# A change to a kernel

A Trainium2 kernel in raw Bass. Each change is traced through the code before it is run; then its result is given, and at the end why.

## The inputs

From the reference program:

~~~python
D_MODEL = 1024
BATCH = 1
SEQ = 128
DEPTH = 2
DEC_BATCH = 1
DEC_SEQ = 128
PAST_LEN = 128
GRID_W = 64
N_MIXERS = 2
N_MLA = (DEPTH + 1) // 2
N_HGRN = DEPTH // 2
N_DENSE = (DEPTH + 1) // 2
N_MOE = DEPTH // 2
N_MOD = 6
EPS = 1e-6
MLA_HEADS = 16
QK_NOPE = 64
QK_ROPE = 32
V_HEAD = 64
Q_LORA = 512
KV_LORA = 256
ROPE_AXIS = QK_ROPE // 2
ROPE_THETA = 10000.0
Q_BLOCK = 128
HG_EXPAND = 128
HG_HEADS = D_MODEL // HG_EXPAND
HG_DK = HG_EXPAND
HG_DV = D_MODEL // HG_HEADS
CHUNK = 16
D_FF = 2816
N_EXPERTS = 8
TOP_K = 2
E_FF = 3584
kernel_name = 'hybrid_mla_hgrn2_diffusion_step'
F32 = jnp.float32
_drawn_inputs = setup_inputs
def setup_inputs(seed: int = 0) -> dict:
    key = jax.random.key(seed)
    ks = iter(jax.random.split(key, 48))
    D = D_MODEL
    def nrm(shape, scale=1.0):
        return jax.random.normal(next(ks), shape, F32) * scale
    def gain(shape):
        return 1.0 + nrm(shape, 0.02)
    return {
        'x_prompt': nrm((BATCH, SEQ, D)),
        'x_sample': nrm((DEC_BATCH, DEC_SEQ, D)),
        'cache_ckv': nrm((DEC_BATCH, N_MLA, PAST_LEN, KV_LORA)),
        'cache_krope': nrm((DEC_BATCH, N_MLA, PAST_LEN, QK_ROPE)),
        'state_hgrn': nrm((DEC_BATCH, N_HGRN, 2, HG_HEADS, HG_DK, HG_DV), 0.5),
        'c': nrm((DEC_BATCH, D)),
        'c_ctx': nrm((D,)),
        'w_ada': nrm((DEPTH, D, N_MOD * D), 0.5 * D ** -0.5),
        'b_ada': nrm((DEPTH, N_MOD * D), 0.02),
        'norm_mix': gain((DEPTH, D)),
        'norm_ffn': gain((DEPTH, D)),
        'mla_w_dq': nrm((N_MLA, D, Q_LORA), D ** -0.5),
        'mla_q_norm': gain((N_MLA, Q_LORA)),
        'mla_w_uq': nrm((N_MLA, Q_LORA, MLA_HEADS, QK_NOPE + QK_ROPE), Q_LORA ** -0.5),
        'mla_w_dkv': nrm((N_MLA, D, KV_LORA + QK_ROPE), D ** -0.5),
        'mla_kv_norm': gain((N_MLA, KV_LORA)),
        'mla_w_uk': nrm((N_MLA, KV_LORA, MLA_HEADS, QK_NOPE), KV_LORA ** -0.5),
        'mla_w_uv': nrm((N_MLA, KV_LORA, MLA_HEADS, V_HEAD), KV_LORA ** -0.5),
        'mla_w_o': nrm((N_MLA, MLA_HEADS, V_HEAD, D), (MLA_HEADS * V_HEAD) ** -0.5),
        'hg_w_q': nrm((N_HGRN, D, D), D ** -0.5),
        'hg_w_f': nrm((N_HGRN, 2, D, D), D ** -0.5),
        'hg_w_i': nrm((N_HGRN, D, D), D ** -0.5),
        'hg_w_g': nrm((N_HGRN, D, D), D ** -0.5),
        'hg_lb_logits': nrm((N_HGRN, 2, D)),
        'hg_o_norm': gain((N_HGRN, HG_DV)),
        'hg_w_o': nrm((N_HGRN, D, D), D ** -0.5),
        'ffn_w1': nrm((N_DENSE, D, D_FF), D ** -0.5),
        'ffn_w3': nrm((N_DENSE, D, D_FF), D ** -0.5),
        'ffn_w2': nrm((N_DENSE, D_FF, D), D_FF ** -0.5),
        'moe_router': nrm((N_MOE, D, N_EXPERTS), D ** -0.5),
        'moe_w1': nrm((N_MOE, N_EXPERTS, D, E_FF), D ** -0.5),
        'moe_w3': nrm((N_MOE, N_EXPERTS, D, E_FF), D ** -0.5),
        'moe_w2': nrm((N_MOE, N_EXPERTS, E_FF, D), E_FF ** -0.5),
        'final_norm': gain((D,)),
    }
def setup_inputs(seed=0):
    import zlib
    import numpy as np
    out = dict(_drawn_inputs(seed))
    spreads = {}
    factors = {'cache_krope': 3.223,
     'state_hgrn': 3.553,
     'norm_mix': 2.792,
     'norm_ffn': 4.72,
     'mla_q_norm': 8.0,
     'mla_kv_norm': 3.062,
     'hg_o_norm': 20.589,
     'final_norm': 8.108}
    for name, (base, spread) in spreads.items():
        noise = np.random.default_rng([zlib.crc32(name.encode()), seed]).standard_normal(out[name].shape)
        drawn = base * np.exp(spread * noise) if base else spread * noise
        out[name] = __import__('jax').numpy.asarray(drawn.astype(out[name].dtype))
    for name, factor in factors.items():
        out[name] = (out[name] * factor).astype(out[name].dtype)
    return out
~~~

## The kernel

This version passes the check below. Parts that the changes do not touch are left out, as marked.

~~~python
from contextlib import ExitStack
import numpy as np
import concourse.bass as bass
from concourse import mybir
F32 = mybir.dt.float32
F32R = mybir.dt.float32r
I32 = mybir.dt.int32
U32 = mybir.dt.uint32
ALU = mybir.AluOpType
ACT = mybir.ActivationFunctionType
AX = mybir.AxisListType
P = 128
D = 1024
DC = D // P
G = 2
T = G * P
# ... lines 17 to 20 left out
HEADS, NOPE, ROPE, VD = 16, 64, 32, 64
QK = NOPE + ROPE
QL, KVL = 512, 256
KEYS = 3 * P
SCALE = float(QK) ** -0.5
GRID_W = 64
ROPE_AXIS = ROPE // 2
# ... lines 28 to 31 left out
HQ = 4
D_FF = 2816
E_FF = 3584
NE = 8
FB = 512
SLOT = 4096
RING = 7
# ... lines 39 to 42 left out
RAW = 6
# ... lines 44 to 56 left out
def constants():
    c = np.zeros((P, N_CONST), np.float32)
    s = np.arange(P)[:, None]
    t = np.arange(P)[None, :]
# ... lines 61 to 63 left out
    def put(name, a):
        lo, hi = _CONST[name]
        c[:a.shape[0], lo:hi] = a
    put("ident", np.eye(P))
    put("within_f", (same & (s <= t)) * 1.0 - (same & (s <= mid_f)) * 1.0)
    put("within_b", (same & (s >= t)) * 1.0 - (same & (s >= mid_b)) * 1.0)
    j = np.arange(NCH)[None, :] * CHUNK
# ... lines 71 to 74 left out
    key = np.arange(2 * P)[None, :] % P
    query = CHUNK * (NCH // 2 * (np.arange(2 * P)[None, :] // P) + s // 32) + s % 32
# ... lines 77 to 79 left out
    put("iota", np.broadcast_to(t, (P, P)))
    rot = np.zeros((QK, QK))
    half = ROPE_AXIS // 2
    for a in range(2):
        for i in range(half):
            lo = NOPE + a * ROPE_AXIS + i
            rot[lo + half, lo] = -1.0
            rot[lo, lo + half] = 1.0
    put("rot", rot)
    tok = np.arange(P)
    inv = (np.float32(THETA) ** (-np.arange(0, ROPE_AXIS, 2, dtype=np.float32) / np.float32(ROPE_AXIS))).astype(np.float32)
    ar = (tok // GRID_W).astype(np.float32)[:, None] * inv
    ac = (tok % GRID_W).astype(np.float32)[:, None] * inv
    ang = np.concatenate([ar, ar, ac, ac], axis=1).astype(np.float32)
    for name, f in (("cos", np.cos), ("sin", np.sin)):
        lo, hi = _CONST[name]
        c[NOPE:QK, lo:hi] = f(ang).T
    return c
def hybrid_step(nc, a, out):
    with ExitStack() as ctx:
        def sb(name, shape, dt=F32):
            return ctx.enter_context(nc.sbuf_tensor(name, shape, dt))
        def sem(name):
# ... lines 103 to 111 stand in the diff
        ones = sb("ones", [P, P])
        cols_a = sb("cols_a", [P, P])
        cols_b = sb("cols_b", [P, ROWS_B])
        cond = sb("cond", [P, DC, G])
        mod = sb("mod", [P, 2, MC, G])
        amp = sb("amp", [P, 2, 2, DC, G])
        rstd = sb("rstd", [P, T])
        eps = sb("eps", [P, 1])
        def cut(lo, shape):
            n = int(np.prod(shape))
            assert lo + n <= ARENA, (lo, n)
            v = arena[:, lo:lo + n]
            if len(shape) == 2:
                v = v.rearrange("p (a b) -> p a b", a=shape[0])
            if len(shape) == 3:
                v = v.rearrange("p (a b c) -> p a b c", a=shape[0], b=shape[1])
            return v, lo + n
        x_rows, o = cut(0, (G, D))
# ... lines 130 to 132 left out
        qT, o = cut(0, (HEADS, T))
        kT, o = cut(o, (HEADS, KEYS))
        v_tok, o = cut(o, (3, D))
# ... lines 136 to 141 left out
        assert o <= oT_end
        ckvT, o = cut(oT_end, (KVL // P, KEYS))
        prob, o = cut(o, (2, KEYS))
        probT, o = cut(o, (2, KEYS))
        smax, o = cut(o, (HEADS, G))
# ... lines 147 to 155 stand in the diff
        i_tok, o = cut(o, (G, D))
        rqT, o = cut(o, (HH, T))
        state, o = cut(o, (2, HQ * P))
# ... lines 159 to 165 stand in the diff
            v = loan[:, lo:lo + int(np.prod(shape))].rearrange("p (a b) -> p a b", a=shape[0])
            lo += int(np.prod(shape))
            assert lo <= 3 * SLOT
            return v
        q_in = borrow((2, HQ * P + CHUNK))
        k_in = borrow((2, HQ * P))
        edge = borrow((2, HQ * P))
        gm = borrow((2, HQ * NCH))
        decay = borrow((2, HQ * NCH * NCH))
        k_out = borrow((HQ, NCH * P))
# ... lines 176 to 184 stand in the diff
        heT_lo, lo = rounded_tensor("tokens_low", lo, (DC, P))
        hidT_hi, lo = rounded_tensor("hidden_high", lo, (2, EFB))
        hidT_lo, lo = rounded_tensor("hidden_low", lo, (2, EFB))
        h_tok, o = cut(lo - RING * SLOT, (G, D))
        y_e, o = cut(o, (D,))
# ... lines 190 to 194 left out
        acc = hT[:, :, :].rearrange("p a b -> p (a b)")
# ... lines 196 to 207 left out
        idx = sb("idx", [P, G, NE], U32)
        over = sb("over", [1, 2], I32)
        y_rows = h_tok
        psum = ctx.enter_context(nc.psum_tensor("banks", [P, 8, 512], F32))
        bank = [psum[:, i, :] for i in range(8)]
# ... lines 213 to 221 left out
        landed = [sem(f"weights_landed{i}") for i in range(RING)]
# ... lines 223 to 244 left out
        h_scaled, h_ready = sem("mixer_input_scaled"), sem("mixer_input_ready")
# ... lines 246 to 256 left out
        neg_ready = sem("negated_max_ready")
        exp_done = sem("exp_done")
        prob_ready = sem("probs_ready")
        pt_ready, pt_taken = sem("probsT_ready"), sem("probsT_taken")
# ... lines 261 to 267 stand in the diff
        fr_ready = sem("front_ready")
        gm_done, diff_done = sem("mids_copied"), sem("diff_done")
        eq_done, ek_done, edge_exp, decay_done = (sem("eq_done"), sem("ek_done"), sem("edge_exp"),
                                                  sem("decay_done"))
# ... lines 272 to 297 left out
        def kmaj(w, cols):
            return w[:, cols].rearrange("(k p) n -> p k n", p=P)
        blocks = []
        def add(name, src):
            assert src.shape[1] * src.shape[2] <= SLOT
            blocks.append((name, src))
        NA = N_MOD * D // 512
        NA_FIRST = 4
        def add_ada(layer, first, end):
            for j in range(first, end):
                add(("ada", layer, j), kmaj(a["w_ada"][layer], slice(512 * j, 512 * j + 512)))
        add_ada(0, 0, NA_FIRST)
        add(("dq",), kmaj(a["mla_w_dq"][0], slice(0, QL)))
        add(("dkv",), kmaj(a["mla_w_dkv"][0], slice(0, KVL + ROPE)))
        uq = a["mla_w_uq"][0].rearrange("c h d -> c (h d)")
        for j in range(2):
            add(("uq", j), kmaj(uq, slice(8 * QK * j, 8 * QK * (j + 1))))
        add(("uk",), kmaj(a["mla_w_uk"][0].rearrange("c h d -> c (h d)"), slice(0, HEADS * NOPE)))
        add(("uv",), kmaj(a["mla_w_uv"][0].rearrange("c h d -> c (h d)"), slice(0, HEADS * VD)))
        add_ada(0, NA_FIRST, NA)
        for j in range(2):
            add(("wo", j), kmaj(a["mla_w_o"][0].rearrange("h v d -> (h v) d"), slice(512 * j, 512 * j + 512)))
        ffn_blocks = [(lo, min(FB, D_FF - lo)) for lo in range(0, D_FF, FB)]
        for b, (lo, n) in enumerate(ffn_blocks):
            add(("w1", b), kmaj(a["ffn_w1"][0], slice(lo, lo + n)))
            add(("w3", b), kmaj(a["ffn_w3"][0], slice(lo, lo + n)))
            add(("w2", b), a["ffn_w2"][0][lo:lo + n, :].rearrange("(k p) n -> p k n", p=P))
            add_ada(1, 2 * b, 2 * b + 2)
        assert 2 * len(ffn_blocks) == NA
        for n in range(2):
            for j in range(2):
                add(("f", n, j), kmaj(a["hg_w_f"][0, n], slice(512 * j, 512 * j + 512)))
        for w, name in (("hg_w_i", "i"), ("hg_w_q", "q"), ("hg_w_g", "g"), ("hg_w_o", "o")):
            for j in range(2):
                add((name, j), kmaj(a[w][0], slice(512 * j, 512 * j + 512)))
        N0 = len(blocks)
        number = {b[0]: n for n, b in enumerate(blocks)}
        def spent(n):
            kind, *at = blocks[n][0]
            if kind == "ada":
                return ada_ready, NA * at[0] + at[1] + 1
            if kind == "f":
# ... lines 340 to 346 stand in the diff
                    "i": (iq_ready, 2 * j + 2), "q": (iq_ready, 2 * j + 6), "g": (g_ready, 2 * j + 2),
                    "o": (wo_ready, 2 * j + 6)}[kind]
        AHEAD = 2
        assert NPC % RAW == 0 and NPC % PARTS == 0
        def landings(p):
            return sum(16 if i % 3 == 2 else 32 for i in range(p % RAW, p + 1, RAW))
        TURN_LANDINGS = [sum(16 if i % 3 == 2 else 32 for i in range(r, NPC, RAW)) for r in range(RAW)]
        def count_at(it, each, value):
            return it * each + value
# ... lines 356 to 366 stand in the diff
            return ada_rows_ffn if layer else ada_rows_start if j < NA_FIRST else ada_rows_mla
        def ffn_ada_steps(f):
            if f == D_FF // P - 1:
                return range(NA - 2, NA + 1)
# ... lines 371 to 375 left out
        def _(sp):
            sp.wait_ge(consts_in, 16)
            sp.wait_ge(rows_in, 16 * 11)
            for n, (name, src) in enumerate(blocks):
                if n >= RING:
                    sp.wait_ge(*spent(n - RING))
                sp.dma_start(slot(n, src.shape[1], src.shape[2]), src).then_inc(landed[n % RING], 16)
            def load_piece(p, e):
                dst = raw[:, p % RAW, :]
                b, part = p % NPC // 3, p % 3
                if part < 2:
                    rows = slice(D // 2 * part, D // 2 * (part + 1))
                    dst = dst.rearrange("p (k w n) -> p k w n", k=DC // 2, w=2)
                    for w, name in enumerate(("moe_w1", "moe_w3")):
                        src = a[name][0, bass.ds(e, 1), rows, EFB * b:EFB * (b + 1)]
                        sp.dma_start(dst[:, :, w, :], src.rearrange("e (k p) n -> p (e k) n", p=P)).then_inc(piece_landed[p % RAW], 16)
                else:
                    src = a["moe_w2"][0, bass.ds(e, 1), EFB * b:EFB * (b + 1), :]
                    sp.dma_start(dst.rearrange("p (k n) -> p k n", k=EFB // P),
# ... lines 395 to 440 left out
        def _(pe):
            def mm(o_, l, r, start, stop):
                return pe.matmul(o_, lhsT=l, rhs=r, start=start, stop=stop, skip_group_check=True)
            def chunk_product(dst, w, cols, rhs, kc, norm=None):
                for k in range(kc):
                    if norm is not None:
# ... lines 447 to 452 stand in the diff
                        pe.wait_ge(nsq, SQUARES_BEFORE[i] + 1)
                    elif k % 2 == 0:
                        pe.wait_ge(nsq, SQUARES_BEFORE[i] + k // 2 + 1)
                    last = mm(bank[7][:, 0:T], ones[:, :], src[:, k, :], k == 0, k == kc - 1)
# ... lines 457 to 466 left out
            def ada_products(layer, j):
                w = have(pe, ("ada", layer, j))
                for k in range(DC):
                    q = k % 4
                    last = mm(ada_bank[layer][0][P // 4 * q:P // 4 * q + G, :], cond[:, k, :], w[:, k, :], k < 4, k >= DC - 4)
                last.then_inc(ada_ready, 1)
            def ada_turn(layer, j):
                pe.wait_ge(ada_copied, NA * layer + j + 1)
                if NA * layer + j:
                    pe.wait_ge(ada_mod, NA * layer + j)
                for m in range(4):
                    last = mm(ada_bank[layer][1][:, P * m:P * m + P], ada_rows(layer, j)[:, P * m:P * m + P], con("pick"), True, True)
                last.then_inc(ada_cols, 1)
            def ada_step(layer, s, first, end):
                if s > first:
                    ada_turn(layer, s - 1)
                if s < end:
                    ada_products(layer, s)
            pe.wait_ge(sets, 3)
            norm_sums(0, DC, hT)
# ... lines 487 to 490 left out
            w = have(pe, ("dq",))
            for j in range(2):
                for m in range(2):
                    last = chunk_product(bank[j][:, T * m:T * m + T], w, slice(P * (2 * j + m), P * (2 * j + m) + P), hT, DC,
                                         norm=0 if j == m == 0 else None)
                last.then_inc(cq_ready, 1)
            w = have(pe, ("dkv",))
            for m in range(2):
                last = chunk_product(bank[2][:, T * m:T * m + T], w, slice(P * m, P * m + P), hT, DC)
            last.then_inc(cq_ready, 1)
            last = chunk_product(bank[3][0:QK, 0:T], w, slice(KVL - NOPE, KVL + ROPE), hT, DC)
# ... lines 502 to 532 left out
            for j in range(6):
                t, half = j // 2, j % 2
# ... lines 535 to 541 left out
            for j in range(5):
                if j < 4:
                    pe.wait_ge(uv_taken, 6)
                    src = qT[0:QK, 4 * j:4 * j + 4, P:T]
                    dst = bank[j][0:QK, :].rearrange("p (a b) -> p a b", a=4)
                else:
                    pe.wait_ge(rot_taken, 1)
                    src = kT[0:QK, 0, P:T]
                    dst = bank[0][0:QK, 0:P]
                mm(dst, con("rot", QK), src, True, True).then_inc(rot_ready, 1)
# ... lines 552 to 555 left out
            for i in range(HEADS + 3):
                if i < HEADS:
# ... lines 558 to 564 left out
                    mm(bank[h % 2][:, 0:P], qT[0:QK, h, 0:P], kT[0:QK, h, 0:P], True, True)
                    mm(bank[h % 2][:, P:KEYS], qT[0:QK, h, P:T], kT[0:QK, h, P:KEYS], True, True).then_inc(sc_ready, 1)
                if 2 <= i < HEADS + 2:
# ... lines 568 to 574 left out
                if i >= 3:
# ... lines 576 to 580 left out
                    r = slice(VD * (h % 2), VD * (h % 2) + VD)
                    mm(ob[r, 0:P], v_tok[:, 0, VD * h:VD * h + VD], probT[:, h % 2, 0:P], True, True)
                    for t in (1, 2):
                        last = mm(ob[r, P:T], v_tok[:, t, VD * h:VD * h + VD], probT[:, h % 2, P * t:P * t + P], t == 1, t == 2)
# ... lines 585 to 587 left out
            def out_projection(turn, names, rhs):
                for j in range(4):
                    if j % 2 == 0:
                        w = have(pe, names[j // 2])
                    for m in range(2):
                        c = (2 * j + m) % 4
                        last = chunk_product(bank[j][:, T * m:T * m + T], w, slice(P * c, P * c + P), rhs, DC)
                    last.then_inc(wo_ready, 1)
            pe.wait_ge(ao_taken, HEADS // 2)
            out_projection(0, [("wo", 0), ("wo", 1)], oT)
# ... lines 598 to 619 stand in the diff
                for s in ffn_ada_steps(f):
                    if s == 0:
                        pe.wait_ge(ada_clear, 2)
                    ada_step(1, s, 0, NA)
            ffn_out(nf - 1)
            pe.wait_ge(x_new, 8)
            norm_sums(4, DC, hT)
            for j in range(8):
                b, g = j // 2, j % 2
                w = have(pe, ("f", b // 2, b % 2))
# ... lines 630 to 633 left out
                for k in range(DC):
                    if j == 0:
                        pe.wait_ge(h_ready, 2 * DC + k + 1)
                    last = mm(bank[j % 4][:, :], hT[:, k, P * g:P * g + P], w[:, k, :], k == 0, k == DC - 1)
                last.then_inc(z_ready, 1)
            for j in range(4):
                half, g = j // 2, j % 2
                w = have(pe, ("i", half))
                pe.wait_ge(z_taken, j + 5)
                for k in range(DC):
                    last = mm(bank[j][:, :], hT[:, k, P * g:P * g + P], w[:, k, :], k == 0, k == DC - 1)
                last.then_inc(iq_ready, 1)
            for j in range(4):
                w = have(pe, ("q", j // 2))
                pe.wait_ge(i_taken, j + 1)
                for m in range(2):
                    c = (2 * j + m) % 4
                    last = chunk_product(bank[j][:, T * m:T * m + T], w, slice(P * c, P * c + P), hT, DC)
                last.then_inc(iq_ready, 1)
            def front(b):
# ... lines 654 to 664 left out
                for h in range(HQ):
                    cols = slice(D * n + P * (HQ * hq + h), D * n + P * (HQ * hq + h) + P)
                    lo = _CONST["within_" + way][0]
                    mm(bank[h // 2][:, (P + NCH) * (h % 2):(P + NCH) * (h % 2 + 1)], l_tok[:, g, cols],
                       cst[:, lo:lo + P + NCH], True, True)
                    last = pe.transpose(bank[2][:, P * h:P * h + P], k_tok[:, g, cols], ident)
                if g == 0:
                    cols = slice(D * n + P * HQ * hq, D * n + P * HQ * (hq + 1))
                    last = mm(bank[3][:, :], con("to_end_" + way), l_tok[:, g, cols], True, True)
                last.then_inc(fr_ready, 1)
            def scores(b):
                pe.wait_ge(qin_done, b + 1)
                for h in range(HQ):
# ... lines 678 to 680 left out
                    for c in range(NCH):
                        r = 32 * (c % 4)
                        at = 2 * P * (h % 2) + P * (c // 4)
# ... lines 684 to 693 left out
            def outputs(b):
# ... lines 695 to 706 left out
                else:
                    if b:
                        pe.wait_ge(st_taken, b)
                    for h in range(HQ):
                        hh = HQ * hq + h
                        last = mm(bank[7][:, P * h:P * h + P], edge[:, b % 2, P * h:P * h + P], i_tok[:, g, P * hh:P * hh + P], True, True)
# ... lines 713 to 722 left out
            for j in range(4):
                w = have(pe, ("g", j // 2))
                for m in range(2):
                    c = (2 * j + m) % 4
                    last = chunk_product(bank[j][:, T * m:T * m + T], w, slice(P * c, P * c + P), hT, DC)
# ... lines 728 to 730 left out
            for j in range(4):
                last = mm(bank[j][:, :], ones[:, :], o_sq[:, 2 * j:2 * j + 2, :].rearrange("p a b -> p (a b)"), True, True)
# ... lines 733 to 735 left out
            norm_sums(6, DC, hT)
            for j in range(4):
                g, q = j // 2, j % 2
                for m in range(4):
                    pe.wait_ge(h_ready, 3 * DC + 4 * q + m + 1)
                    last = pe.transpose(bank[j][:, P * m:P * m + P], hT[:, 4 * q + m, P * g:P * g + P], ident)
                last.then_inc(htT, 1)
            pe.wait_ge(router_in, 16)
            for g in range(G):
                for k in range(DC):
                    last = mm(bank[7][:, NE * g:NE * g + NE], hT[:, k, P * g:P * g + P], router[:, k, :], k == 0, k == DC - 1)
            last.then_inc(lg_ready, 1)
            pe.wait_ge(chosen_ready, 1)
            mm(bank[7][:, 32:40], con("to_end_b"), chosen[:, 0, :], True, True)
            mm(bank[7][:, 40:48], con("to_end_b"), chosen[:, 1, :], True, False)
            mm(bank[7][:, 40:48], ones[:, :], chosen[:, 0, :], False, True)
            mm(bank[7][:, 48:56], ones[:, :], chosen[:, 0, :], True, False)
            mm(bank[7][:, 48:56], ones[:, :], chosen[:, 1, :], False, True).then_inc(rank_ready, 1)
            pe.wait_ge(plan_ready, 1)
            pe.wait_ge(ht_taken, 4)
            def gather(it1):
                pe.wait_ge(sel_ready, it1)
                for half in range(2):
                    for m in range(4):
                        c = 4 * half + m
# ... lines 761 to 770 stand in the diff
                    pe.wait_ge(split, count_at(it, NPC, p + 1))
                    for k in range(DC // 2):
                        c = DC // 2 * half + k
                        w = [t[:, p % PARTS, 2 * EFB * k:2 * EFB * (k + 1)] for t in (parts_hi, parts_lo)]
                        last = products(bank[b % 2], (heT_hi[:, c, :], heT_lo[:, c, :]), w, c == 0, c == DC - 1)
# ... lines 776 to 783 left out
                def down(b):
# ... lines 785 to 787 left out
                    for m in range(2):
                        x = [t[:, b % 2, P * m:P * m + P] for t in (hidT_hi, hidT_lo)]
                        for half in range(2):
                            at = D * m + 512 * half
                            w = [t[:, p % PARTS, at:at + 512] for t in (parts_hi, parts_lo)]
                            last = products(bank[2 + half], x, w, b == 0 and m == 0, b == EB - 1 and m == 1)
# ... lines 794 to 815 left out
                for j in range(4):
                    if j == 3:
                        pe.wait_ge(acc_added, count_at(it, 4, 2))
                    for m in range(2):
                        c = 2 * j + m
                        last = mm(scatter_bank(j)[:, T * m:T * m + T], y_e[:, P * c:P * c + P], wselT, True, True)
# ... lines 822 to 830 left out
            norm_sums(7, DC, hT)
            for j in range(8):
# ... lines 833 to 836 left out
                for m in range(2):
                    last = pe.transpose(bank[j % 4][:, P * m:P * m + P], hT[:, 2 * q + m, P * g:P * g + P], ident)
                last.then_inc(yT_ready, 1)
        @block.scalar
        def _(act):
# ... lines 842 to 845 left out
                act.wait_ge(act_chain, count[0])
            def squares(i, dst, src):
                act.activation(dst, src, ACT.Square).then_inc(nsq, 1)
            def x_squares(ready, before):
# ... lines 850 to 856 stand in the diff
                    for g in range(G):
# ... lines 858 to 863 stand in the diff
            act.dma_start(cst[:, :], a["constants"]).then_inc(consts_in, 16)
            for g, name in enumerate(("x_prompt", "x_sample")):
                act.dma_start(x_rows[:, g, :], a[name][0]).then_inc(rows_in, 16)
            act.dma_start(rows_a[0:R_NMIX, :], a["b_ada"].rearrange("l (r p) -> (l r) p", p=P)).then_inc(rows_in, 16)
            act.dma_start(rows_a[R_NMIX:R_NFFN, :], a["norm_mix"].rearrange("l (r p) -> (l r) p", p=P)).then_inc(rows_in, 16)
            act.dma_start(rows_a[R_NFFN:P, :], a["norm_ffn"].rearrange("l (r p) -> (l r) p", p=P)).then_inc(rows_in, 16)
            for row, name in ((R_QN, "mla_q_norm"), (R_KVN, "mla_kv_norm"), (R_ON, "hg_o_norm"), (R_C, "c")):
                n = a[name].shape[1] // P
# ... lines 872 to 882 left out
            add_shift(0, 0, 0)
            act.wait_ge(kv_taken, 4)
            squares(1, hT[:, 0:4, :], cqT)
            squares(2, hT[:, 4:6, :], ckvT[:, :, 0:T])
            root(2)
            for h2 in range(HEADS // 2):
                act.wait_ge(uq_ready, h2 + 1)
                act.copy(qT[0:QK, 2 * h2:2 * h2 + 2, :], bank[h2 % 4][0:QK, :].rearrange("p (a b) -> p a b", a=2)).then_inc(uq_taken, 1)
                if h2 == 3:
                    root(3)
            for h2 in range(HEADS // 2):
                act.wait_ge(uk_ready, h2 + 1)
                act.copy(kT[0:NOPE, 2 * h2, :], bank[h2 % 4][0:NOPE, 0:KEYS])
                act.copy(kT[0:NOPE, 2 * h2 + 1, :], bank[h2 % 4][NOPE:2 * NOPE, 0:KEYS]).then_inc(uk_taken, 1)
# ... lines 897 to 899 left out
            for i in range(HEADS + 3):
                if i < HEADS:
# ... lines 902 to 907 left out
                    act.activation(prob[:, h % 2, P:KEYS], bank[h % 2][:, P:KEYS], ACT.Exp, bias=sneg[:, h, 1:2], scale=SCALE,
                                   accum_out=ssum[:, h, 1:2]).then_inc(exp_done, 1)
                if 2 <= i < HEADS + 2:
# ... lines 911 to 914 left out
                    if h >= 2:
                        act.wait_ge(ao_ready, h - 1)
                    act.copy(probT[:, h % 2, :], bank[2 + h % 2][:, 0:KEYS]).then_inc(pt_taken, 1)
                if i >= 3 and (i - 3) % 2:
# ... lines 919 to 932 stand in the diff
            def z_place(tile, j):
                b, g = j // 2, j % 2
                lo = D * (b // 2) + 512 * (b % 2)
                return tile[:, g, lo:lo + 512]
# ... lines 937 to 947 left out
            for j in range(4):
                half, g = j // 2, j % 2
                act.wait_ge(iq_ready, j + 1)
                act.copy(i_tok[:, g, 512 * half:512 * half + 512], bank[j][:, :]).then_inc(i_taken, 1)
            def take_outputs(b):
                g, hq, n = b // 4, b // 2 % 2, b % 2
                act.wait_ge(ro_done, b + 1)
                if n:
                    act.copy(rqT[:, HQ * hq:HQ * hq + HQ, P * g:P * g + P],
                             bank[6][:, :].rearrange("p (a b) -> p a b", a=HQ)).then_inc(ro_taken, 1)
                if g == 0:
                    if b >= 2:
                        act.wait_ge(st_stored[b % 2], 16 * (b // 2))
                    act.copy(state[:, b % 2, :], bank[7]).then_inc(st_taken, 1)
            def exponentials(b):
# ... lines 963 to 967 left out
                act.copy(pairs(gm[:, now, :], NCH), sums4[:, :, :, P:P + NCH]).then_inc(gm_done, 1)
# ... lines 969 to 1012 left out
            def round_piece(it, p):
# ... lines 1014 to 1020 left out
                act.copy(parts_hi[:, p % PARTS, :], raw[:, p % RAW, :]).then_inc(rounded, 1)
# ... lines 1022 to 1027 left out
            for j in range(4):
                g, q = j // 2, j % 2
                act.wait_ge(htT, j + 1)
                act.copy(h_tok[:, g, 512 * q:512 * q + 512], bank[j][:, :]).then_inc(ht_taken, 1)
# ... lines 1032 to 1035 left out
            def take_gathered(it1):
                for half in range(2):
                    act.wait_ge(ga_ready, 2 * it1 - 1 + half)
                    act.copy(heT_hi[:, 4 * half:4 * half + 4, :],
                             bank[5 + half].rearrange("p (a b) -> p a b", a=4)).then_inc(he_hi, 1)
            def expert(it):
# ... lines 1042 to 1046 left out
                def hidden_high(b):
# ... lines 1048 to 1050 left out
                    act.copy(hidT_hi[:, b % 2, :], bank[4][:, 0:EFB]).then_inc(ehT_hi, 1)
                for b in range(EB):
                    if b:
                        silu(b - 1)
                    for part in range(3):
                        p = AHEAD + 3 * b + part
                        round_piece(it, p)
                        if part == 0:
                            if b:
                                hidden_high(b - 1)
                            else:
                                act.wait_ge(wt_ready, it + 1)
                                act.copy(wselT, bank[4][:, T:2 * T]).then_inc(wt_taken, 1)
# ... lines 1064 to 1067 left out
                for half in range(2):
                    act.copy(y_e[:, 512 * half:512 * half + 512], bank[2 + half]).then_inc(y_taken, 1)
# ... lines 1070 to 1080 left out
            for j in range(8):
                q, g = j // 2, j % 2
                act.wait_ge(yT_ready, j + 1)
                act.copy(y_rows[:, g, 256 * q:256 * q + 256], bank[j % 4][:, 0:256]).then_inc(yT_taken, 1)
        @block.vector
        def _(dve):
# ... lines 1087 to 1096 left out
            def modulated_norm(norm, layer, which):
                for c in range(DC):
                    for g in range(G):
                        cols = slice(P * g, P * g + P)
# ... lines 1101 to 1114 left out
            def ada_step(layer, s, first, end):
                if s > first:
                    dve.wait_ge(ada_cols, NA * layer + s)
# ... lines 1118 to 1122 left out
                if s < end:
                    dve.wait_ge(ada_ready, NA * layer + s + 1)
                    dve.tensor_copy(ada_rows(layer, s), ada_bank[layer][0]).then_inc(ada_copied, 1)
# ... lines 1126 to 1155 left out
            dve.tensor_copy(ckvT[:, :, T:KEYS], bank[4][:, 0:2 * P].rearrange("p (a b) -> p a b", a=2))
            dve.tensor_copy(kT[NOPE:QK, 0, T:KEYS], bank[4][NOPE:QK, 2 * P:3 * P]).then_inc(cacheT_taken, 1)
            dve.wait_ge(kv_taken, 4)
            root(1, QL)
            for c in range(QL // P):
                last = dve.scalar_tensor_tensor(cqT[:, c, :], cqT[:, c, :], cols_b[:, R_QN + c:R_QN + c + 1], rstd[:, :],
                                                ALU.mult, ALU.mult)
            last.then_inc(nout, 1)
            root(2, KVL)
            for c in range(KVL // P):
                last = dve.scalar_tensor_tensor(ckvT[:, c, 0:T], ckvT[:, c, 0:T], cols_b[:, R_KVN + c:R_KVN + c + 1], rstd[:, :],
                                                ALU.mult, ALU.mult)
            last.then_inc(nout, 1)
            for j in range(6):
                t, half = j // 2, j % 2
                dve.wait_ge(uv_ready, j + 1)
                dve.tensor_copy(v_tok[:, t, 512 * half:512 * half + 512], bank[j % 4][:, :]).then_inc(uv_taken, 1)
            cos, sin = (cst[NOPE:QK, _CONST[n][0]:_CONST[n][1]] for n in ("cos", "sin"))
            for j in range(5):
# ... lines 1175 to 1183 left out
                dve.tensor_tensor(w, r, sin.unsqueeze(1).broadcast_to([ROPE, n, P]), ALU.mult)
                then(dve.tensor_tensor(v, v, cos.unsqueeze(1).broadcast_to([ROPE, n, P]), ALU.mult))
# ... lines 1186 to 1190 left out
            dve.tensor_copy(kT[NOPE:QK, 1:HEADS, :], kT[NOPE:QK, 0:1, :].broadcast_to([ROPE, HEADS - 1, KEYS])).then_inc(krep, 1)
            for i in range(HEADS + 1):
                if i < HEADS:
# ... lines 1194 to 1196 left out
                    then(dve.tensor_reduce(smax[:, h, 1:2], bank[h % 2][:, P:KEYS], AX.X, ALU.max))
                    dve.tensor_scalar(sneg[:, h, :], smax[:, h, :], -SCALE, None, ALU.mult).then_inc(neg_ready, 1)
                if i >= 1:
                    h = i - 1
                    dve.wait_ge(exp_done, h + 1)
                    then(dve.reciprocal(smax[:, h, :], ssum[:, h, :]))
                    dve.tensor_scalar(prob[:, h % 2, 0:P], prob[:, h % 2, 0:P], smax[:, h, 0:1], None, ALU.mult)
                    dve.tensor_scalar(prob[:, h % 2, P:KEYS], prob[:, h % 2, P:KEYS], smax[:, h, 1:2], None, ALU.mult).then_inc(prob_ready, 1)
                if i % 2:
# ... lines 1206 to 1221 stand in the diff
                    ada_step(1, s, 0, NA)
            gains(1, 0, 2 * NA)
            gains(1, 1, 2 * NA)
            dve.wait_ge(hid_used, D_FF // P)
            residual(0, GATE_FFN, 4)
            dve.wait_ge(x_new, 8)
            root(4, D)
            modulated_norm(2, 1, 0)
            for j in range(8):
                b, g = j // 2, j % 2
                lo = D * (b // 2) + 512 * (b % 2)
                lz, kz, z = l_tok[:, g, lo:lo + 512], k_tok[:, g, lo:lo + 512], bank[j % 4][:, :]
                dve.wait_ge(z_ln, j + 1)
                then(dve.scalar_tensor_tensor(lz, z, 0.0, lz, ALU.min, ALU.subtract))
                dve.tensor_tensor(kz, lz, z, ALU.subtract).then_inc(z_taken, 1)
# ... lines 1237 to 1242 left out
            def differences(b):
# ... lines 1244 to 1246 left out
                for h in range(HQ):
                    last = dve.tensor_tensor(d4[:, h], g4[:, h, :].unsqueeze(2).broadcast_to([P, NCH, NCH]),
                                             g4[:, h, :].unsqueeze(1).broadcast_to([P, NCH, NCH]), ALU.subtract)
                then(last)
                dve.tensor_scalar(decay[:, b % 2, :], decay[:, b % 2, :], 0.0, None, ALU.min).then_inc(diff_done, 1)
            def scaled(b):
# ... lines 1253 to 1255 left out
                dve.tensor_tensor(heads(qv), heads(qv), rqT[:, HQ * hq:HQ * hq + HQ, P * g:P * g + P], ALU.mult).then_inc(qin_done, 1)
                dve.wait_ge(ek_done, b + 1)
                dve.tensor_tensor(kv, kv, bank[2], ALU.mult).then_inc(kin_done, 1)
                dve.wait_ge(edge_exp, b + 1)
                if g == 0:
                    at = D * n + P * HQ * hq
                    dve.tensor_tensor(ev, ev, k_tok[:, g, at:at + P * HQ], ALU.mult).then_inc(edge_done, 1)
                else:
                    dve.wait_ge(ro_done, b - 1)
                    dve.wait_ge(qin_done, b + 1)
                    dve.tensor_tensor(ev.rearrange("p (a t) -> p a t", t=CHUNK), qv.rearrange("p (a t) -> p a t", t=CHUNK),
                                      gm_exp[:, now, :].unsqueeze(2).broadcast_to([P, HQ * NCH, CHUNK]),
                                      ALU.mult).then_inc(edge_done, 1)
            differences(0)
            scaled(0)
            for b in range(8):
# ... lines 1272 to 1275 left out
                for h in range(HQ):
                    if b:
                        dve.wait_ge(ko_used, HQ * (b - 1) + h + 1)
                    dve.tensor_tensor(k_out[:, h, :].rearrange("p (c j t) -> p c j t", c=NCH, j=NCH),
                                      heads(k_in[:, b % 2, :])[:, h, :].rearrange("p (j t) -> p j t", j=NCH).unsqueeze(1).broadcast_to([P, NCH, NCH, CHUNK]),
                                      d4[:, h].unsqueeze(3).broadcast_to([P, NCH, NCH, CHUNK]), ALU.mult).then_inc(ko_ready, 1)
# ... lines 1282 to 1295 left out
            dve.scalar_tensor_tensor(rqT, rqT, cols_b[:, R_ON:R_ON + 1], sgT, ALU.mult, ALU.mult).then_inc(o_scaled, 1)
# ... lines 1297 to 1300 left out
            def split_piece(it, p):
                dve.wait_ge(rounded, count_at(it, NPC, p + 1))
                dve.tensor_tensor(parts_lo[:, p % PARTS, :], raw[:, p % RAW, :], parts_hi[:, p % PARTS, :].bitcast(F32),
                                  ALU.subtract).then_inc(split, 1)
            def tokens_low(it1):
                for half in range(2):
                    dve.wait_ge(he_hi, 2 * it1 - 1 + half)
                    v = slice(4 * half, 4 * half + 4)
                    dve.tensor_tensor(heT_lo[:, v, :], bank[5 + half].rearrange("p (a b) -> p a b", a=4),
                                      heT_hi[:, v, :].bitcast(F32), ALU.subtract).then_inc(he_lo, 1)
# ... lines 1311 to 1315 left out
            dve.tensor_scalar(small[:, :, 1:2], small[:, :, 0:1], -1.0, None, ALU.mult).then_inc(lg_max, 1)
# ... lines 1317 to 1355 left out
            def expert(it):
                def hidden(b):
# ... lines 1358 to 1360 left out
                    dve.tensor_tensor(e_hid[:, b % 2, :], e_silu[:, b % 2, :], bank[b % 2][:, EFB:2 * EFB], ALU.mult).then_inc(ehid, 1)
                def hidden_low(b):
                    dve.wait_ge(ehT_hi, count_at(it, EB, b + 1))
                    dve.tensor_tensor(hidT_lo[:, b % 2, :], bank[4][:, 0:EFB], hidT_hi[:, b % 2, :].bitcast(F32),
                                      ALU.subtract).then_inc(ehT_lo, 1)
# ... lines 1366 to 1405 left out
            for c in range(DC):
                dve.scalar_tensor_tensor(hT[:, c, :], xT[:, c, :], cols_b[:, R_FIN + c:R_FIN + c + 1], rstd[:, :],
                                         ALU.mult, ALU.mult).then_inc(nout, 1)
# ... lines 1409 to 1427 left out
~~~

## The check

Each version is built for the chip and then run in the instruction-level simulator with its race detector on. The run must end, and the outputs must be finite and agree with the reference within bounds. A version can fail by a data race, a semaphore race, a deadlock, NaN or inf, wrong values, a read of memory that it has not written, or a refusal by the build. The simulator fills memory that was never written with NaN and refuses most reads of bytes that still belong to an earlier tile. The race detector takes semaphore waits and drains, with what follows from them, as order. Queue order serves between TensorE's matmuls and transposes, except in the row-tile case below; on another engine it does not order a compute instruction's write after an earlier compute instruction's read, whatever the distance. It also counts as data races, when nothing orders them, two engines on one PSUM bank and 32-partition quadrant, reads included; two matmuls from different row tiles of one tiling mode into one bank and quadrant; and two Pool instructions in which different Q7 cores both read or both write the same 16 partitions, the cores being counted from each operand's start partition. A wait on an engine's compute instruction covers its earlier compute instructions. Most reads of SBUF or PSUM bytes last written under another tensor's name are refused, padding included.

## Change 1, to the kernel above

~~~diff
--- before.py
+++ after.py
@@ -103,9 +103,8 @@
             return ctx.enter_context(nc.semaphore(name))
         ARENA = 17800
         base = -(-nc.sbuf_base // 32) * 32
-        pool_floats = sb("pool", [P, RING * SLOT + ARENA])
-        ring = pool_floats[:, 0:RING * SLOT].rearrange("p (r n) -> p r n", r=RING)
-        arena = pool_floats[:, RING * SLOT:RING * SLOT + ARENA]
+        ring = sb("ring", [P, RING, SLOT])
+        arena = sb("arena", [P, ARENA])
         xT = sb("xT", [P, DC, T])
         hT = sb("hT", [P, DC, T])
         cst = sb("cst", [P, N_CONST])
@@ -147,9 +146,20 @@
         ssum, o = cut(o, (HEADS, G))
         sneg, o = cut(o, (HEADS, G))
         ckv_out = probT.rearrange("p a b -> p (a b)")[:, 0:KVL]
-        silu_g, o = cut(0, (2, T))
-        hid, o = cut(o, (3, T))
-        ada_rows_ffn, o = cut(o, (512,))
+        def rounded_tensor(name, lo, shape):
+            t = nc.alloc_sbuf_tensor_at(name, [P] + list(shape), F32R, offset=base + 4 * lo)
+            return t, lo + int(np.prod(shape))
+        dense_hi, lo = rounded_tensor("dense_high", RING * SLOT, (2, 3, DC * P))
+        dense_lo, lo = rounded_tensor("dense_low", lo, (2, 3, DC * P))
+        assert lo - RING * SLOT <= HEADS * (T + KEYS) + 3 * D
+        x_hi, lo = rounded_tensor("input_high", lo, (DC, T))
+        x_lo, lo = rounded_tensor("input_low", lo, (DC, T))
+        hid_hi, lo = rounded_tensor("dense_hidden_high", lo, (2, T))
+        hid_lo, lo = rounded_tensor("dense_hidden_low", lo, (2, T))
+        assert lo <= RING * SLOT + ARENA
+        silu_g = hT[:, 0:2, :]
+        hid = hT[:, 2:4, :]
+        ada_rows_ffn = hT[:, 4:6, :].rearrange("p a b -> p (a b)")
         ada_rows_mla = hT[:, 0:2, :].rearrange("p a b -> p (a b)")
         l_tok, o = cut(0, (G, 2 * D))
         k_tok, o = cut(o, (G, 2 * D))
@@ -159,7 +169,7 @@
         attn, o = cut(o, (2, HQ * P))
         masked, o = cut(o, (2, HQ, 2 * P))
         gm_exp, o = cut(o, (2, HQ * NCH))
-        loan = pool_floats[:, 0:3 * SLOT]
+        loan = ring[:, 0:3, :].rearrange("p r n -> p (r n)")
         lo = 0
         def borrow(shape):
             nonlocal lo
@@ -176,9 +186,6 @@
         sgT, _ = cut(0, (DC, T))
         o_sq, _ = cut(G * 2 * D, (DC, T))
         raw = nc.alloc_sbuf_tensor_at("pieces", [P, RAW, PIECE], F32, offset=base)
-        def rounded_tensor(name, lo, shape):
-            t = nc.alloc_sbuf_tensor_at(name, [P] + list(shape), F32R, offset=base + 4 * lo)
-            return t, lo + int(np.prod(shape))
         parts_hi, lo = rounded_tensor("weights_high", RAW * PIECE, (PARTS, PIECE))
         parts_lo, lo = rounded_tensor("weights_low", lo, (PARTS, PIECE))
         heT_hi, lo = rounded_tensor("tokens_high", lo, (DC, P))
@@ -261,7 +268,11 @@
         ao_ready, ao_taken = sem("attn_out_ready"), sem("attn_out_taken")
         wo_ready = sem("wo_ready")
         gu_ready, silu_done = sem("gate_up_ready"), sem("silu_done")
-        hid_ready, hid_used = sem("hidden_ready"), sem("hidden_used")
+        hid_ready, hid_high, hid_split, hid_used = (sem("hidden_ready"), sem("hidden_high_ready"), sem("hidden_split"),
+                                                    sem("hidden_used"))
+        x_high, x_split = sem("input_high_ready"), sem("input_split")
+        up_rounded, up_split = sem("dense_gate_up_rounded"), sem("dense_gate_up_split")
+        down_rounded, down_split = sem("dense_down_rounded"), sem("dense_down_split")
         z_ready, z_ln, z_lz, z_taken, k_done = (sem("z_ready"), sem("z_softplus"), sem("z_log_ready"),
                                                 sem("z_taken"), sem("k_done"))
         iq_ready, i_taken, q_taken = sem("iq_ready"), sem("i_taken"), sem("rq_taken")
@@ -340,7 +351,7 @@
                 return z_ready, 4 * at[0] + 2 * at[1] + 2
             if kind in ("w1", "w3", "w2"):
                 f_end = sum(c for _, c in ffn_blocks[:at[0] + 1]) // P
-                return (hid_used if kind == "w2" else gu_ready), f_end
+                return (down_split, f_end) if kind == "w2" else (up_split, 2 * f_end - (kind == "w1"))
             j = at[0] if at else 0
             return {"dq": (cq_ready, 2), "dkv": (cq_ready, 4), "uq": (uq_ready, 4 * j + 4),
                     "uk": (uk_ready, HEADS // 2), "uv": (uv_ready, 6), "wo": (wo_ready, 2 * j + 2),
@@ -356,11 +367,21 @@
         SHIFT = RING - 1 - (N0 - 1) % RING
         def slot(n, k, cols):
             return ring[:, (n + SHIFT) % RING, 0:k * cols].rearrange("p (k n) -> p k n", k=k)
-        def have(pe, name):
+        def have(engine, name):
             n = number[name]
-            pe.wait_ge(landed[n % RING], 16 * (n // RING + 1))
+            engine.wait_ge(landed[n % RING], 16 * (n // RING + 1))
             _, k, cols = blocks[n][1].shape
             return slot(n, k, cols)
+        def dense_source(f, w):
+            b = f * P // FB
+            at, cols = P * f - FB * b, ffn_blocks[b][1]
+            block_at = ring[:, (number[(("w1", "w3", "w2")[w], b)] + SHIFT) % RING, :]
+            if w == 2:
+                return block_at[:, D * (at // P):D * (at // P + 1)].rearrange("p (k n) -> p k n", k=DC)
+            return block_at[:, 0:DC * cols].rearrange("p (k n) -> p k n", k=DC)[:, :, at:at + P]
+        def dense_part(parts, f, w):
+            return parts[:, f % 2, w, :].rearrange("p (k n) -> p k n", k=DC)
+        DENSE_FIRST = ((0, 0), (0, 1), (0, 2), (1, 0), (1, 1))
         SQUARES_BEFORE = (0, 4, 5, 6, 10, 14, 15, 19)
         ada_bank = ((bank[6], bank[7]), (bank[2], bank[3]))
         def ada_rows(layer, j):
@@ -447,6 +468,10 @@
                         pe.wait_ge(h_ready, DC * norm + k + 1)
                     last = mm(dst, w[:, k, cols], rhs[:, k, :], k == 0, k == kc - 1)
                 return last
+            def products(dst, x, w, start, stop):
+                mm(dst, x[0], w[0], start, False)
+                mm(dst, x[1], w[0], False, False)
+                return mm(dst, x[0], w[1], False, stop)
             def norm_sums(i, kc, src):
                 for k in range(kc):
                     if kc < DC:
@@ -598,22 +623,24 @@
             norm_sums(3, DC, hT)
             nf = D_FF // P
             def ffn_out(f):
-                b = f * P // FB
-                w = have(pe, ("w2", b))
-                pe.wait_ge(hid_ready, f + 1)
+                pe.wait_ge(down_split, f + 1)
+                pe.wait_ge(hid_split, f + 1)
+                w = [dense_part(t, f, 2) for t in (dense_hi, dense_lo)]
                 for c in range(DC):
-                    last = mm(bank[4 + c // 2][:, T * (c % 2):T * (c % 2) + T], w[:, f - b * FB // P, P * c:P * c + P],
-                              hid[:, f % 3, :], f == 0 and c % 2 == 0, f == nf - 1)
+                    last = products(bank[4 + c // 2][:, T * (c % 2):T * (c % 2) + T], [t[:, c, :] for t in w],
+                                    (hid_hi[:, f % 2, :], hid_lo[:, f % 2, :]), f == 0 and c % 2 == 0, f == nf - 1)
                 last.then_inc(hid_used, 1)
             for f in range(nf):
-                b = f * P // FB
-                fi = f - b * FB // P
                 if f >= 2:
                     pe.wait_ge(hid_ready, f - 1)
-                for half, name in enumerate(("w1", "w3")):
-                    w = have(pe, (name, b))
-                    last = chunk_product(bank[f % 2][:, T * half:T * half + T], w, slice(P * fi, P * fi + P), hT, DC,
-                                         norm=1 if f == half == 0 else None)
+                for half in range(2):
+                    pe.wait_ge(up_split, 2 * f + half + 1)
+                    w = [dense_part(t, f, half) for t in (dense_hi, dense_lo)]
+                    for k in range(DC):
+                        if f == half == 0:
+                            pe.wait_ge(x_split, k + 1)
+                        last = products(bank[f % 2][:, T * half:T * half + T], [t[:, k, :] for t in w],
+                                        (x_hi[:, k, :], x_lo[:, k, :]), k == 0, k == DC - 1)
                 last.then_inc(gu_ready, 1)
                 if f >= 1:
                     ffn_out(f - 1)
@@ -761,10 +788,6 @@
                         for g in range(G):
                             last = mm(bank[5 + half][:, P * m:P * m + P], h_tok[:, g, P * c:P * c + P], sel[:, g, :], g == 0, g == 1)
                     last.then_inc(ga_ready, 1)
-            def products(dst, x, w, start, stop):
-                mm(dst, x[0], w[0], start, False)
-                mm(dst, x[1], w[0], False, False)
-                return mm(dst, x[0], w[1], False, stop)
             def expert(it):
                 def gate_up(b, half):
                     p = 3 * b + half
@@ -850,7 +873,7 @@
                 for j in range(DC // 2):
                     act.wait_ge(ready, before + j + 1)
                     act.activation(hT[:, 2 * j:2 * j + 2, :], xT[:, 2 * j:2 * j + 2, :], ACT.Square).then_inc(nsq, 1)
-            def add_shift(norm, layer, which):
+            def add_shift(norm, layer, which, high=None):
                 shift = (SHIFT_MIX, SHIFT_FFN)[which]
                 for c in range(DC):
                     act.wait_ge(h_scaled, DC * norm + c + 1)
@@ -858,6 +881,9 @@
                         v = hT[:, c, P * g:P * g + P]
                         last = act.activation(v, v, ACT.Identity, bias=mod[:, layer, DC * shift + c, g:g + 1])
                     last.then_inc(h_ready, 1)
+                    if high is not None:
+                        act.wait_ge(h_ready, DC * norm + c + 1)
+                        act.copy(high[:, c, :], hT[:, c, :]).then_inc(x_high, 1)
             def root(n):
                 act.wait_ge(nrec, n)
                 act.activation(rstd[:, :], rstd[:, :], ACT.Sqrt).then_inc(nroot, 1)
@@ -919,14 +945,32 @@
                     pair = (i - 3) // 2
                     act.wait_ge(ao_ready, 2 * pair + 2)
                     act.copy(oT[:, pair, :], bank[4 + pair % 2][:, 0:T]).then_inc(ao_taken, 1)
+            def round_dense(f, w):
+                have(act, (("w1", "w3", "w2")[w], f * P // FB))
+                if f >= 2:
+                    act.wait_ge(gu_ready if w < 2 else hid_used, f - 1)
+                act.copy(dense_part(dense_hi, f, w), dense_source(f, w)).then_inc(up_rounded if w < 2 else down_rounded, 1)
+            for f, w in DENSE_FIRST:
+                round_dense(f, w)
             x_squares(x_new, 0)
             root(4)
-            add_shift(1, 0, 1)
-            for f in range(D_FF // P):
+            add_shift(1, 0, 1, high=x_hi)
+            nf = D_FF // P
+            for f in range(nf):
                 act.wait_ge(gu_ready, f + 1)
                 if f >= 2:
                     act.wait_ge(hid_ready, f - 1)
                 act.activation(silu_g[:, f % 2, :], bank[f % 2][:, 0:T], ACT.Silu).then_inc(silu_done, 1)
+                if f + 2 < nf:
+                    round_dense(f + 2, 0)
+                act.wait_ge(hid_ready, f + 1)
+                if f >= 2:
+                    act.wait_ge(hid_used, f - 1)
+                act.copy(hid_hi[:, f % 2, :], hid[:, f % 2, :]).then_inc(hid_high, 1)
+                if f + 2 < nf:
+                    round_dense(f + 2, 1)
+                if f + 1 < nf:
+                    round_dense(f + 1, 2)
             x_squares(x_new, 4)
             root(5)
             add_shift(2, 1, 0)
@@ -1206,16 +1250,33 @@
                     ada_step(0, NA_FIRST + i // 2, NA_FIRST, NA)
             ada_step(0, NA, NA_FIRST, NA)
             gains(0, 1, NA)
+            def split_dense(f, w):
+                dve.wait_ge(*((up_rounded, 2 * f + w + 1) if w < 2 else (down_rounded, f + 1)))
+                dve.tensor_tensor(dense_part(dense_lo, f, w), dense_source(f, w), dense_part(dense_hi, f, w).bitcast(F32),
+                                  ALU.subtract).then_inc(up_split if w < 2 else down_split, 1)
+            for f, w in DENSE_FIRST:
+                split_dense(f, w)
             residual(0, GATE_MIX, 0, (wo_ready, 0))
             dve.wait_ge(x_new, 4)
             root(3, D)
             modulated_norm(1, 0, 1)
             dve.memset(bank[2], 0.0).then_inc(ada_clear, 1)
-            for f in range(D_FF // P):
+            for c in range(DC):
+                dve.wait_ge(x_high, c + 1)
+                dve.tensor_tensor(x_lo[:, c, :], hT[:, c, :], x_hi[:, c, :].bitcast(F32), ALU.subtract).then_inc(x_split, 1)
+            nf = D_FF // P
+            for f in range(nf):
                 dve.wait_ge(silu_done, f + 1)
-                if f >= 3:
-                    dve.wait_ge(hid_used, f - 2)
-                dve.tensor_tensor(hid[:, f % 3, :], silu_g[:, f % 2, :], bank[f % 2][:, T:2 * T], ALU.mult).then_inc(hid_ready, 1)
+                dve.tensor_tensor(hid[:, f % 2, :], silu_g[:, f % 2, :], bank[f % 2][:, T:2 * T], ALU.mult).then_inc(hid_ready, 1)
+                if f + 2 < nf:
+                    split_dense(f + 2, 0)
+                dve.wait_ge(hid_high, f + 1)
+                dve.tensor_tensor(hid_lo[:, f % 2, :], hid[:, f % 2, :], hid_hi[:, f % 2, :].bitcast(F32),
+                                  ALU.subtract).then_inc(hid_split, 1)
+                if f + 2 < nf:
+                    split_dense(f + 2, 1)
+                if f + 1 < nf:
+                    split_dense(f + 1, 2)
                 for s in ffn_ada_steps(f):
                     if s == 0:
                         dve.wait_ge(ada_clear, 2)
~~~

### Trace

1. Hunks in order.
- `pool` becomes two tensors, `ring` and `arena`.
- New F32R tensors `dense_hi/lo`, `x_hi/lo`, `hid_hi/lo` are placed over the arena. `silu_g`, `hid`, `ada_rows_ffn` move into `hT`.
- `loan` becomes a view of `ring`; `rounded_tensor` moves up.
- New semaphores: `hid_high`, `hid_split`, `x_high`, `x_split`, `up_*`, `down_*`.
- `spent` for w1/w3/w2 now names `up_split`/`down_split`.
- New `dense_source`, `dense_part`, `DENSE_FIRST`; `products` moves up.
- PE: the FFN uses three products per chunk, banks 0/1 and 4 to 7.
- ACT: `add_shift` copies `x_hi`; `round_dense`; `hid_hi` copy.
- DVE: `split_dense`, `x_lo`, `hid_lo`; the `hid_used` wait is dropped.

2. Layout, in floats from the arena start. `dense_hi` 0..6144, `dense_lo` 6144..12288. The first assert: 16·(256+384)+3072 = 13312 ≥ 12288. `x_hi` 12288..14336, `x_lo` ..16384, `hid_hi` ..16896, `hid_lo` ..17408 ≤ 17800. The ring is 114688 bytes, a multiple of 32, so the arena follows directly; total space is unchanged. In the attention phase `qT` is 0..4096, `kT` 4096..10240, `v_tok` 10240..13312. The placement of `oT` is left out; the assert keeps the dense parts below 13312.

3. Do the early `dense_hi` writes meet attention reads? `round_dense` for `DENSE_FIRST` runs on ACT after the attention loop, whose last trip waits `ao_ready` 16; that covers PE's reads of `qT`, `kT`, `v_tok`. Parts (0,0),(0,1),(0,2),(1,0),(1,1) fill `dense_hi` 0..5120. DVE's `split_dense` waits `up_rounded`/`down_rounded` and inherits that order, writing 6144..11264. ACT's own earlier `qT`/`kT` copies were read by PE behind `uq_taken`/`uk_taken`. This closes on the `ao_ready` wait.

4. Ring deadlock? Blocks: ada 0-3, dq 4, dkv 5, uq 6-7, uk 8, uv 9, ada 10-17, wo 18-19, then w1/w3/w2 b0 at 20-22, ada 23-24, b1 at 25-27. Loading 20-22 needs blocks 13-15 spent (`ada_ready` 8-10), which belongs to the attention phase. Block 25 needs `wo_ready` 2, 27 needs `up_split` 7, 28 needs 8, 29 needs `down_split` 4, 30 needs `ada_ready` 13.
- `up_split` counts (f,w) as 2f+w+1: w1 of b0 ends at (3,0) = 7 = 2·4−1, w3 at 8. Counts agree.
- (3,0),(3,1) are split in trip 1; block 27 is needed by `round_dense(4,2)` in trip 3.
- Block 30 (w1 b2) is needed by ACT in trip 6, after ada step 0 of layer 1. `ffn_ada_steps` for f < 21 is left out; the need moves two trips earlier than before, and with 12 steps over 22 trips no printed line shows a cycle.

5. Dense part reuse. `round_dense(f+2, 0/1)` overwrites parity f%2. It waits `gu_ready` f+1, so PE's reads are done; PE waited `up_split` 2f+half+1, so DVE's reads are done too. `round_dense(f+1,2)` waits `hid_used` f for f+1 ≥ 2, that is `ffn_out(f−1)`, which PE issues after gate-up f and which needs `hid_split` f from DVE trip f−1. No cycle. `dense_lo` writes follow through `*_rounded`.

6. `x_hi` writes over 12288..14336, the tail of `v_tok` and whatever follows. They come after `root(4)`, downstream of `x_new` 4 and `wo_ready`, so the out projection has finished reading `oT`. `act.wait_ge(h_ready, DC*norm+c+1)` orders the copy after the shift. `x_lo` waits `x_high` c+1.

7. `hT` reuse. `silu_g` is written after `gu_ready` f+1; PE's f=0 waited `x_split` 8, which covers all reads of `hT` by DVE and ACT. `ada_rows_ffn` is written after `ada_ready` 13, which PE raises after gate-up 0, so it is covered likewise.

8. The dropped `hid_used` wait. DVE writes `hid[f%2]` in trip f; earlier readers are ACT's `hid_hi` copy and DVE's `hid_lo` op of trip f−2. DVE waited `hid_high` f−1 in trip f−2, covering ACT. For DVE's own read: `silu_done` f+1 follows `gu_ready` f+1, and PE issues `ffn_out(f−2)`, with `hid_split` f−1, before gate-up f. The chain holds. `hid_hi` waits `hid_used` f−1; `hid_lo` inherits through `hid_high`.

9. After the loop, `x_squares(x_new, 4)` writes `hT` behind `x_new`, downstream of `hid_used` 22 and the DVE `gains`. `l_tok`/`k_tok` writes follow `z_ready`, later still.

10. PSUM. Bank f%2: Silu reads, then DVE after `silu_done`, then PE after `hid_ready` f−1; unchanged. Half 1's `start` clears bits, not data, of the finished half 0 (the Trainium skill, PSUM — Partial Sum Buffer). In `ffn_out`, c odd at f=0 overwrites on its first product and adds on the next two; correct. Orientation: `products(dst, weights, inputs)` gives w_hi·x_hi + w_lo·x_hi + w_hi·x_lo, with lhsT [128,128] and rhs [128,256].

11. Names. The check refuses most reads of bytes last written under another tensor's name, padding included. All arena floats 0..17408 now get written under new names during the FFN, so each later read as `arena` needs a fresh `arena` write.
- New tensors: each part is written whole before its read; (1,2) is written in trip 0.
- HGRN tiles: `l_tok` 0..4096, `k_tok` ..8192, `i_tok` ..10240, `rqT` ..12288, `state` ..13312, `attn` ..14336, `masked` ..16384, `gm_exp` ..16448. Before the change these also held stale attention data under `pool`, so a read of stale bytes was tolerated. A one-time clearing or partial write of `masked` or `attn` would now matter; those lines are left out.
- `ckv_out` lies in `probT`, beyond `oT_end`, and is stored by DMA at lines left out; if still in flight, `hid_lo` would overlap it. `probT` is rewritten in attention, so that store was already ordered before.

12. The split of `pool`. MoE: `h_tok` is cut at `lo - RING*SLOT`; rounded tensors span ring and arena by their own names as before. `loan` covers slots 0-2 of `ring`, written and read as `ring`. `raw` is written by DMA before reads. The split does not alter addresses given step 2.

13. Legality. `act.copy` of F32 into F32R, `tensor_tensor` with a `.bitcast(F32)` input and F32R output, all start at partition 0 in SBUF, with offsets that are multiples of 4 bytes. The strided source `[:, :, at:at+P]` is [128,8,128], matching `dense_part`. For b=5, cols=256, `at` is 0 or 128. For w=2, row `at//P` of w2 gives 1024 floats as 8×128, matching `t[:, c, :]`. On the accuracy of a float32r split the Trainium skill does not say; only the lo·lo term is dropped.

14. Semaphore waits. `round_dense` adds ACT waits on `landed`; a slot is refilled only after `spent`, which now follows the DVE split and so ACT's read. One DMA per slot is in flight. Each new semaphore has a single incrementing engine, in order.

15. Weighing. No printed line yields a certain fault. Possible ones lie in unseen lines: stale arena reads under the new names (G), or a ring cycle with ada steps (D). The riskiest printed access is the `hid[f%2]` write without `hid_used`, closed by `pe.wait_ge(hid_split, f + 1)` through `gu_ready` and `silu_done`. The forecast is a pass.

Verdict before the run: it passes the check (chance of passing: 62 in 100).

### Result

The version passed the check.

## Why change 1 passed

A near version read memory that it had not written, or went out of bounds:

~~~text
RuntimeError: Attempt to read data for sbuf tensor ring_raw_49 (id: 18) accessed memory that's potentially conflicting with
  - pool (line 101, 
~~~

From that version to this one:

~~~diff
--- before.py
+++ after.py
@@ -104,7 +104,6 @@
         ARENA = 17800
         base = -(-nc.sbuf_base // 32) * 32
-        pool_floats = sb("pool", [P, RING * SLOT + ARENA])
-        ring = pool_floats[:, 0:RING * SLOT].rearrange("p (r n) -> p r n", r=RING)
-        arena = pool_floats[:, RING * SLOT:RING * SLOT + ARENA]
+        ring = sb("ring", [P, RING, SLOT])
+        arena = sb("arena", [P, ARENA])
         xT = sb("xT", [P, DC, T])
         hT = sb("hT", [P, DC, T])
@@ -151,5 +150,4 @@
             t = nc.alloc_sbuf_tensor_at(name, [P] + list(shape), F32R, offset=base + 4 * lo)
             return t, lo + int(np.prod(shape))
-        ring_raw = nc.alloc_sbuf_tensor_at("ring_raw", [P, RING, SLOT], F32, offset=base)
         dense_hi, lo = rounded_tensor("dense_high", RING * SLOT, (2, 3, DC * P))
         dense_lo, lo = rounded_tensor("dense_low", lo, (2, 3, DC * P))
@@ -172,5 +170,5 @@
         masked, o = cut(o, (2, HQ, 2 * P))
         gm_exp, o = cut(o, (2, HQ * NCH))
-        loan = pool_floats[:, 0:3 * SLOT]
+        loan = ring[:, 0:3, :].rearrange("p r n -> p (r n)")
         lo = 0
         def borrow(shape):
@@ -378,5 +376,5 @@
             b = f * P // FB
             at, cols = P * f - FB * b, ffn_blocks[b][1]
-            block_at = ring_raw[:, (number[(("w1", "w3", "w2")[w], b)] + SHIFT) % RING, :]
+            block_at = ring[:, (number[(("w1", "w3", "w2")[w], b)] + SHIFT) % RING, :]
             if w == 2:
                 return block_at[:, D * (at // P):D * (at // P + 1)].rearrange("p (k n) -> p k n", k=DC)
~~~

The easiest place to break is `dense_source`, the new read of landed weight blocks by ACT and DVE. The deciding rule is the check's, and the message applies it: most reads of bytes last written under another tensor's name are refused. SP writes each block through `slot(n, ...)`, a view of `ring`. Here `block_at = ring[:, (number[...] + SHIFT) % RING, :]` reads that same tensor and slot, after `have(act, ...)` waits on `landed`; DVE inherits the order through `up_rounded`/`down_rounded`.

In the near version `ring` was a view of `pool`, and `block_at` read `ring_raw`, a second tensor placed at `offset=base` that no printed line writes. The DMAs had left those bytes under `pool`, hence "ring_raw_49 ... conflicting with pool". The message names no instruction; the reader is likely the first `round_dense(0, 0)` copy. The older alias `raw` at the same offset is safe because `load_piece` writes it under its own name first.

The alias addressed the same landed bytes, so harm on a chip is unlikely (not run). `products` omits the low·low term, as the MoE path already did; that is precision only. The pass says nothing about float32r behaviour on the chip.

The trace in hindsight. Steps 11 and 12 (names), with 5 to 8 (reuse order), carried the forecast. The trace never stated that `dense_source` reads `ring`, the DMA's own name, which is what separated this version from the near one.

In step 11, "All arena floats 0..17408 now get written under new names" holds: `dense_hi`/`dense_lo` end at 12288 and `x_hi` starts there. Its words "`probT` is rewritten in attention, so that store was already ordered before" are unsupported, a guess, since `ckv_out`'s writer and store are left out. Steps 3, 4, 6 and 11 rested on left-out lines (`oT`, `ffn_ada_steps`, HGRN tiles). The pass settles those doubts for the simulator only.

To carry over. When a change adds a reader of bytes that a DMA or another engine already fills, or places tensors with `alloc_sbuf_tensor_at` over existing ones, check that the tensor named in the read is the one named in the last write of those bytes.
